# A change to a kernel

A Trainium2 kernel in raw Bass. Each change is traced through the code before it is run; then its result is given, and at the end why.

## The inputs

From the reference program:

~~~python
D_MODEL = 1024
BATCH = 1
SEQ = 512
DEPTH = 1
CHUNK = 64
Q_BLOCK = 128
MEM_LEN = 256
MIX_WIDTH = D_MODEL
FOX_WIDTH = MIX_WIDTH // 2
FOX_HEAD_DIM = 64
FOX_HEADS = FOX_WIDTH // FOX_HEAD_DIM
GLA_WIDTH = MIX_WIDTH - FOX_WIDTH
GLA_HEADS = 4
GLA_VALUE_DIM = GLA_WIDTH // GLA_HEADS
GLA_KEY_DIM = GLA_VALUE_DIM // 2
GLA_KEY_WIDTH = GLA_HEADS * GLA_KEY_DIM
GLA_GATE_RANK = 16
GLA_TAU = 16.0
XATTN_HEADS = 4
XATTN_HEAD_DIM = D_MODEL // XATTN_HEADS
D_FF = 4 * D_MODEL
EPS = 1e-6
IN_SIZES = (FOX_WIDTH, FOX_WIDTH, FOX_WIDTH, FOX_HEADS,
            GLA_KEY_WIDTH, GLA_KEY_WIDTH, GLA_WIDTH, GLA_GATE_RANK, GLA_WIDTH)
IN_WIDTH = sum(IN_SIZES)
HEAD_DIM = 64
DA_HEADS = 8
DA_V_DIM = 2 * HEAD_DIM
NSA_HEADS = 16
NSA_GROUPS = 2
NSA_HPG = NSA_HEADS // NSA_GROUPS
CMP_BLOCK = 32
CMP_STRIDE = 16
CMP_HIDDEN = 256
SLC_BLOCK = 64
SLC_TOPN = 16
WIN = 512
SLC_Q_BLOCK = 64
D_FF_2 = 2816
ROPE_THETA = 10000.0
NEG_INF = -1e30
FORCE_SCORE = 1e9
NSA_GATE_W = 3 * NSA_HEADS
def setup_inputs(seed=0):
    out = dict(first_inputs(seed))
    for name, value in second_inputs(seed + 1).items():
        if name != "x":
            out[name + "_2"] = value
    return out
def setup_inputs(seed=0):
    import zlib
    import numpy as np
    out = dict(_drawn_inputs(seed))
    spreads = {}
    factors = {'norm_mix_g': 2.891,
     'fox_b_f': 3.05,
     'fox_q_norm_g': 8.0,
     'fox_k_norm_g': 8.0,
     'gla_b_gate': 8.0,
     'gla_out_norm_g': 6.88,
     'norm_xattn_g': 8.0,
     'norm_mem_g': 8.0,
     'xattn_q_norm_g': 8.0,
     'xattn_k_norm_g': 8.0,
     'norm_mlp_g': 3.374,
     'ffn1_norm_2': 4.391,
     'mix_norm_2': 3.837,
     'da_head_norm_2': 35.056,
     'cmp_pos_2': 24.956,
     'ffn2_norm_2': 13.514}
    for name, (base, spread) in spreads.items():
        noise = np.random.default_rng([zlib.crc32(name.encode()), seed]).standard_normal(out[name].shape)
        drawn = base * np.exp(spread * noise) if base else spread * noise
        out[name] = __import__('jax').numpy.asarray(drawn.astype(out[name].dtype))
    for name, factor in factors.items():
        out[name] = (out[name] * factor).astype(out[name].dtype)
    return out
~~~

## The kernel

This version passes the check below. Parts that the changes do not touch are left out, as marked.

~~~python
from contextlib import ExitStack
import numpy as np
import concourse.bass as bass
from concourse import mybir
ALU = mybir.AluOpType
ACT = mybir.ActivationFunctionType
F32 = mybir.dt.float32
F32R = mybir.dt.float32r
AX = mybir.AxisListType
PART = 128
T, M, D = 512, 256, 1024
KT = D // PART
PC = 256
QT = T // PART
HALF = 64
D_FF, D_FF2 = 4096, 2816
CMP_L, CMP_S = 32, 16
NCMP = (T - CMP_L) // CMP_S + 1
# ... lines 19 to 23 left out
W1_COL, at = {}, 0
for name_, width_ in (("fq", 512), ("fk", 512), ("fv", 512), ("ff", 8), ("gqk", 512), ("gv", 512), ("glr", 16), ("gr", 512)):
    W1_COL[name_] = at
    at += width_
W2_COL, at = {}, 0
for name_, width_ in (("q", 1024), ("k", 1024), ("v", 1024), ("nq", 1024), ("kv", 768), ("gate", 48), ("ga", 1024), ("gb", 1024)):
# ... lines 30 to 36 stand in the diff
    P0[name_] = at
    at += count_
PANELS = at
ROWS, at = {}, 0
for name_, count_ in (("norm_mix_g", 8), ("norm_xattn_g", 8), ("norm_mem_g", 8), ("norm_mlp_g", 8),
                      ("ffn1_norm_2", 8), ("mix_norm_2", 8), ("ffn2_norm_2", 8), ("final_norm_2", 8),
                      ("gla_out_norm_g", 4), ("da_head_norm_2", 8), ("gla_b_gate", 2), ("xattn_q_norm_g", 2),
                      ("xattn_k_norm_g", 2), ("fox_q_norm_g", 1), ("fox_k_norm_g", 1), ("cmp_pos_2", 32)):
    ROWS[name_] = at
    at += count_
NROWS = at
# ... lines 48 to 107 left out
CONSTS, CAT = constants()
N_ROW_LOADS = len(ROWS) + 2
def build(nc, d, out):
    ctx = ExitStack()
    with ctx:
        def sb(name, shape, dt=F32):
            return ctx.enter_context(nc.sbuf_tensor(name, shape, dt))
        def sem(name):
            return ctx.enter_context(nc.semaphore(name))
        h = sb("h", [PART, KT, T])
        xh = sb("xh", [PART, KT, T], F32R)
        xl = sb("xl", [PART, KT, T], F32R)
        ah = sb("ah", [PART, KT, T], F32R)
        al = sb("al", [PART, KT, T], F32R)
        raw = sb("raw", [PART, 2, KT, PC])
        wh = sb("wh", [PART, 2, KT, PC], F32R)
        wl = sb("wl", [PART, 2, KT, PC], F32R)
        cst = sb("cst", [PART, CONSTS.shape[1]])
        gT = sb("gT", [PART, NROWS])
        foxb = sb("foxb", [8, 1])
        lam = sb("lam", [PART, 4])
# ... lines 129 to 152 left out
        def bank(name):
            return ctx.enter_context(nc.psum_tensor(name, [PART, 512], F32))
        pl = [bank("lin0"), bank("lin1")]
        ps = [bank("score0"), bank("score1")]
        pt = [bank("turned0"), bank("turned1")]
        po = [bank("mix0"), bank("mix1")]
        def c_(name, n, rows=PART):
            return cst[0:rows, CAT[name]:CAT[name] + n]
        ident = c_("ident", PART)
        ones = c_("ones", PART)
        eps = c_("eps", 1)
        def gcol(name, k):
            return gT[:, ROWS[name] + k:ROWS[name] + k + 1]
        ld_const, ld_rows, ld_x, ld_mem, ld_late = sem("ld_const"), sem("ld_rows"), sem("ld_x"), sem("ld_mem"), sem("ld_late")
        raw_in = [sem("raw_in0"), sem("raw_in1")]
        hi_done, conv_done = sem("hi_done"), sem("conv_done")
        lin_done = sem("lin_done")
        lin_freed = [sem("lin_freed0"), sem("lin_freed1")]
        st_t, st_c = sem("st_t"), sem("st_c")
        nm_sq, nm_ac, nm_mm, nm_std, nm_rs, nm_xn, nm_hi, nm_lo = (sem("nm_" + n) for n in ("sq", "ac", "mm", "std", "rs", "xn", "hi", "lo"))
        hn_mm, hn_std, hn_rs, hn_out = (sem("hn_" + n) for n in ("mm", "std", "rs", "out"))
        ls_a, ls_v = sem("ls_a"), sem("ls_v")
        at_st, at_ks = sem("at_st"), sem("at_ks")
        at_s, at_m, at_p, at_t, at_pt, at_o, at_r, at_cf, at_of = (sem("at_" + n) for n in ("s", "m", "p", "t", "pt", "o", "r", "cf", "of"))
        cs_a, cs_m, cs_s = sem("cs_a"), sem("cs_m"), sem("cs_s")
        fin_n, fin_ss, fin_std, fin_rs = sem("fin_n"), sem("fin_ss"), sem("fin_std"), sem("fin_rs")
        fin_t, fin_g, fin_hi, fin_read = sem("fin_t"), sem("fin_g"), sem("fin_hi"), sem("fin_read")
        rp_t, rp_a, rp_b = sem("rp_t"), sem("rp_a"), sem("rp_b")
        gl_g, gl_st, gl_v, gl_kt, gl_kn, gl_a, gl_at, gl_i, gl_s, gl_oi, gl_on, gl_sv, gl_hi = (
            sem("gl_" + n) for n in ("g", "st", "v", "kt", "kn", "a", "at", "i", "s", "oi", "on", "sv", "hi"))
        ml_u, ml_hi, ml_lo = sem("ml_u"), sem("ml_hi"), sem("ml_lo")
        lam_s, lam_p, lam_d = sem("lam_s"), sem("lam_p"), sem("lam_d")
# ... lines 185 to 190 stand in the diff
        A = Arena()
        x_in, mem_in, rows_in, lp_in = A(QT, D), A(M // PART, D), A(PART), A(4, HALF)
        A = Arena()
# ... lines 194 to 197 left out
        A = Arena()
        SM, PB, PTs = A(2, T), A(2, T), A(2, T)
        att_end = A.at
        A = Arena(att_end)
        X_on = A(2, QT, PART)
# ... lines 203 to 209 stand in the diff
        G_z, G_e = A(2, T), A(2, T)
        G_b = A(2, T)
        G_dec = A(2, T // HALF)
# ... lines 213 to 217 left out
        G_lr = [x[0:16, KT - 1, :] for x in (ah, al)]
        A = Arena(att_end)
# ... lines 220 to 225 left out
        A = Arena(N_end)
        E_t, E_u = A(2, T), A(2, T)
        A = Arena(att_end)
# ... lines 229 to 231 left out
        A = Arena(att_end)
# ... lines 233 to 240 left out
        S_h1 = A(2, 2, 2 * NCMP)
        assert A.at <= AW, A.at
        S_sg = PB
        S_x2 = S_q
# ... lines 245 to 252 stand in the diff
        w_out, w_out2 = tiles(d["w_out"]), tiles(d["w_out_2"][0])
        xwq, xwkv, xwo = tiles(d["xattn_wq"]), tiles(d["xattn_wkv"]), tiles(d["xattn_wo"])
# ... lines 255 to 257 left out
        cw1 = [tiles(d["cmp_w1_2"][0, a]) for a in range(2)]
        block = ctx.enter_context(nc.Block())
# ... lines 260 to 265 stand in the diff
                if name in ("fox_q_norm_g", "fox_k_norm_g"):
                    for a in range(2):
                        sp.dma_start(rows_in[r:r + 1, a * HALF:(a + 1) * HALF], v.rearrange("(a n) -> a n", a=1)).then_inc(ld_rows, 16)
                        n_rows += 1
                    continue
                if name == "cmp_pos_2":
# ... lines 272 to 276 left out
                else:
                    v = v.rearrange("(k p) -> k p", p=PART)
# ... lines 279 to 285 stand in the diff
            sp.dma_start(lp_in[0:1], d["da_lambda_2"]).then_inc(ld_late, 16)
            def load(p, s, src):
                if not (isinstance(p, int) and p < 2):
                    sp.wait_ge(conv_done, p - 1)
                    sp.sem_inc(go_sp, 1)
                sp.dma_start(raw[:, s, 0:src.shape[1], 0:src.shape[2]], src).then_inc(raw_in[s], 16)
            def run(p0, n, w, col, rows=KT):
                if n <= 2:
                    for j in range(n):
                        load(p0 + j, (p0 + j) % 2, w[:, 0:rows, col + j * PC:col + (j + 1) * PC])
                    return
# ... lines 297 to 310 stand in the diff
            run(P0["wout"], 4, w_out, 0)
            run(P0["xk"], 8, xwkv, 0)
            run(P0["xq"], 4, xwq, 0)
            run(P0["xo"], 4, xwo, 0)
            with sp.Fori(0, D_FF // D) as r:
                for j in range(4):
                    load(r * 8 + (P0["mlp"] + j), (P0["mlp"] + j) % 2, mw1[:, :, bass.ds(r * D + j * PC, PC)])
                for j in range(4):
                    load(r * 8 + (P0["mlp"] + 4 + j), (P0["mlp"] + j) % 2, mw2[:, bass.ds(r * KT, KT), j * PC:(j + 1) * PC])
# ... lines 320 to 349 left out
            sp.wait_ge(lin_freed[1], P0["kv"])
            w2 = d["cmp_w2_2"][0].rearrange("a (c p) e -> a p c e", p=PART)
            for a in range(2):
                sp.dma_start(S_w2k[:, :, a * HALF:(a + 1) * HALF], w2[0]).then_inc(ld_late, 16)
            sp.dma_start(S_w2v, w2[1]).then_inc(ld_late, 16)
# ... lines 355 to 363 left out
        def _(pool):
            small = P0["small"]
# ... lines 366 to 388 left out
        def _(pe):
# ... lines 390 to 401 left out
            def panel_t(p, s, act, n=T, kt=KT, m=PART, each=None, paired=False):
                pe.wait_ge(conv_done, p + 1)
                if paired:
                    begin(p, 0)
                    begin(p, 1)
                    for k in range(kt):
                        each(k)
                        for c in range(2):
                            cols = slice(c * PART, (c + 1) * PART)
                            mm = product(pl[c][:, 0:n], (wh[:, s, k, cols], wl[:, s, k, cols]), (act[0][:, k, 0:n], act[1][:, k, 0:n]), k == 0, k == kt - 1)
                            if k == kt - 1:
                                mm.then_inc(lin_done, 1)
                    return
                for c in range(2):
                    begin(p, c)
                    mc = m if isinstance(m, int) else m[c]
                    for k in range(kt):
                        if each and c == 0:
                            each(k)
                        cols = slice(c * PART, c * PART + mc)
                        mm = product(pl[c][0:mc, 0:n], (wh[:, s, k, cols], wl[:, s, k, cols]),
                                     (act[0][:, k, 0:n], act[1][:, k, 0:n]), k == 0, k == kt - 1)
                    mm.then_inc(lin_done, 1)
# ... lines 425 to 437 left out
            X, Y = (xh, xl), (ah, al)
            def normed(call):
                return lambda k: pe.wait_ge(nm_lo, 8 * NORM[call] + k + 1)
            def mean(call, n=T):
                pe.wait_ge(nm_ac, 7 * NORM[call] + 7)
                if NORM[call]:
                    pe.wait_ge(nm_std, NORM[call])
                nc.tensor.matmul(po[0][:, 0:n], ones, N_acc[:, 0:n], start=True, stop=True).then_inc(nm_mm, 1)
# ... lines 446 to 482 left out
            def turn_back(F, src, at=0):
                f = at % 2
                pe.wait_ge(fin_read, F - 1)
                for t in range(QT):
                    mm = nc.tensor.transpose(pt[f][:, t * PART:(t + 1) * PART], src[:, t, :], ident)
                mm.then_inc(fin_t, 1)
            pe.wait_ge(ld_const, 16)
            pe.wait_ge(ld_rows, 16 * N_ROW_LOADS)
            nc.tensor.transpose(pt[0][:, 0:NROWS], rows_in[0:NROWS, :], cst[0:NROWS, CAT["ident"]:CAT["ident"] + NROWS]).then_inc(st_t, 1)
# ... lines 492 to 497 stand in the diff
                src = x_in if g < 9 else mem_in
                k = (g - 1) % KT
# ... lines 500 to 509 stand in the diff
                for a, sq in enumerate(tile_sq):
                    mm = nc.tensor.matmul(po[j % 2][:, 0:sq.shape[-1]], lhs, sq, start=(a == 0), stop=(a == len(tile_sq) - 1))
                mm.then_inc(hn_mm, 1)
# ... lines 513 to 528 stand in the diff
                pe.wait_ge(fin_read, i * 2 + F0["fox"])
                U = i * NG + U0["fox"]
                groups(U, causal_groups(lambda pr, a, tok: X_q[:, 2 * pr + a, tok], lambda pr, a, nk: X_k[:, 2 * pr + a, 0:nk],
                                        lambda pr, a, b: X_v[:, b, bass.ds(i * (2 * PART) + (pr * PART + a * HALF), HALF)], HALF))
# ... lines 533 to 536 left out
            p = P0["gqk"]
# ... lines 538 to 636 left out
            with pe.Fori(0, D_FF // D) as r:
                for j in range(4):
                    panel_t(r * 8 + (P0["mlp"] + j), (P0["mlp"] + j) % 2, X, each=normed("mlp"), paired=j == 0)
                for j in range(4):
                    panel_t(r * 8 + (P0["mlp"] + 4 + j), (P0["mlp"] + j) % 2, Y,
                            each=(lambda k: pe.wait_ge(ml_lo, r * 8 + (MLP0["mlp"] + k + 1))) if j == 0 else None)
            def ffn(name):
                mean(name)
                p0, m0 = P0[name], MLP0[name]
                with pe.Fori(0, 2) as r:
                    for j in range(8):
                        panel_t(r * 12 + (p0 + j), (p0 + j) % 2, X, each=normed(name), paired=j == 0)
                    for j in range(4):
                        panel_t(r * 12 + (p0 + 8 + j), (p0 + j) % 2, Y,
                                each=(lambda k: pe.wait_ge(ml_lo, r * 8 + (m0 + k + 1))) if j == 0 else None)
# ... lines 652 to 696 left out
            for br in range(2):
                q = p + 1 + br
                pe.wait_ge(conv_done, q + 1)
# ... lines 700 to 702 left out
                mm.then_inc(lin_done, 1)
# ... lines 704 to 708 left out
            for a in range(2):
                for part in range(2):
                    q = P0["cmp"] + 2 * a + part
                    pe.wait_ge(conv_done, q + 1)
                    for c in range(2):
                        if part == 0:
                            begin(q, c)
                        if part == 0 and c == 0:
                            pe.wait_ge(cb_lo, 2 * a + 2)
                        for k in range(KT):
# ... lines 719 to 725 stand in the diff
            pe.wait_ge(ld_late, 16 * 6)
            pe.wait_ge(kd, 2)
            for c in range(2):
                mm = nc.tensor.matmul(po[0][:, 0:2 * NCMP], S_w2k[:, c, :], S_h1[:, 0, c, :], start=(c == 0), stop=(c == 1))
            mm.then_inc(cb_o, 1)
            for g in range(2):
                for c in range(2):
                    mm = nc.tensor.matmul(po[1][0:NCMP, g * HALF:(g + 1) * HALF], S_h1[:, 1, c, g * NCMP:(g + 1) * NCMP], S_w2v[:, c, :],
# ... lines 734 to 736 left out
            with pe.Fori(0, 2) as g:
                kv = bass.ds(g, 1)
# ... lines 739 to 765 left out
            for j in range(4):
                panel_t(P0["wout2"] + j, (P0["wout2"] + j) % 2, Y, each=lambda k: pe.wait_ge(mg_lo, k + 1), paired=j == 0)
# ... lines 768 to 778 left out
        def _(act):
# ... lines 780 to 783 left out
            def tile(p, c):
                act.wait_ge(lin_done, p * 2 + (c + 1))
# ... lines 786 to 790 left out
            def squares(name, src, ready, n=T):
                call = NORM[name]
                for k in range(KT):
                    ready(k)
                    if k >= 2:
                        act.wait_ge(nm_ac, 7 * call + max(k - 2, 1))
                    elif call:
                        act.wait_ge(nm_ac, 7 * call)
                    nc.scalar.activation(N_sq[:, k % 2, 0:n], src[:, k, 0:n], ACT.Square).then_inc(nm_sq, 1)
            def mean(name, n=T):
                act.wait_ge(nm_mm, NORM[name] + 1)
                nc.scalar.activation(N_std[:, 0:n], po[0][:, 0:n], ACT.Sqrt, bias=eps, scale=1.0 / D).then_inc(nm_std, 1)
            def norm_high(name, dst, n=T, after=None):
                if after:
                    act.wait_ge(lin_done, 2 * after)
                for k in range(KT):
                    act.wait_ge(nm_xn, 8 * NORM[name] + k + 1)
                    nc.scalar.activation(dst[:, k, 0:n], N_xn[:, k % 2, 0:n], ACT.Copy).then_inc(nm_hi, 1)
            def norm(name, ready, dst=xh):
                squares(name, h, ready)
                mean(name)
                if dst is not None:
                    norm_high(name, dst)
            def after(p0):
                return lambda k: act.wait_ge(lin_freed[k % 2], p0 + k // 2 + 1)
            def groups(U, gs):
                n = len(gs)
                for s in range(n + 2):
# ... lines 819 to 834 left out
                    if j >= 0:
# ... lines 836 to 839 left out
                        nc.scalar.activation(PTs[:, j % 2, 0:w], pt[j % 2][:, 0:w], ACT.Copy).then_inc(at_pt, 1)
# ... lines 841 to 846 left out
            def finish(F, dst, at=0):
                act.wait_ge(fin_t, F + 1)
                act.sem_inc(go_act, 1)
                nc.scalar.activation(dst, pt[at % 2][:, :], ACT.Copy).then_inc(fin_hi, 1)
# ... lines 851 to 883 stand in the diff
            tile(p, 1)
            nc.scalar.activation(G_lr[0], pl[1][0:16, :], ACT.Copy).then_inc(gl_hi, 1)
            act.wait_ge(lin_freed[0], p + 1)
            nc.scalar.activation(X_e[0:8, :], X_z[0:8, :], ACT.Abs).then_inc(ls_a, 1)
            act.wait_ge(ls_a, 1)
# ... lines 889 to 894 stand in the diff
                act.sem_inc(go_act, 1)
                for pr in range(2):
                    for a in range(2):
                        src = X_qk[a * HALF:(a + 1) * HALF, bass.ds(i * 2 + (4 + pr), 1), :].rearrange("p a n -> p (a n)")
                        op = nc.scalar.activation(X_k[0:HALF, 2 * pr + a, :], src, ACT.Copy)
                op.then_inc(at_ks, 1)
                groups(i * NG + U0["fox"], causal_groups())
                for pr in range(2):
                    finish(i * 2 + (F0["fox"] + pr), dyn(ah, i * 2 + pr), pr)
            for a in range(2):
                act.wait_ge(gl_g, a + 1)
                nc.scalar.activation(G_z[:, a, :], po[a][:, :], ACT.Identity, bias=gcol("gla_b_gate", a)).then_inc(ls_a, 1)
# ... lines 907 to 911 left out
            nc.scalar.activation(G_e, G_e, ACT.Ln, bias=c_("one", 1)).then_inc(ls_a, 1)
# ... lines 913 to 923 left out
            for j in range(2):
                for c in range(2):
                    p = P0["gv"] + j
                    tile(p, c)
                    nc.scalar.activation(G_v[:, 2 * c:2 * c + 2, j * PC:(j + 1) * PC], pl[c][:, :].rearrange("p (a n) -> p a n", a=2),
                                         ACT.Copy).then_inc(lin_freed[c], 1)
# ... lines 930 to 932 left out
            with act.Fori(0, QT) as i:
                act.wait_ge(gl_i, i * 2 + 2)
                act.sem_inc(go_act, 1)
                nc.scalar.activation(G_vs, dyn(G_v, i), ACT.Copy).then_inc(gl_v, 1)
# ... lines 937 to 1017 left out
            def da_parts(it):
                for pr in range(2):
                    act.wait_ge(fin_g, it * 2 + (4 + pr + 1))
                    act.sem_inc(go_act, 1)
                    nc.scalar.activation(dyn(ah, it * 2 + pr), D_g[:, pr, :], ACT.Copy).then_inc(fin_hi, 1)
            with act.Fori(0, 2) as r:
                for e in range(2):
# ... lines 1025 to 1034 left out
                    for c in range(2):
                        tile(p + 2, c)
                        act.sem_inc(go_act, 1)
                        nc.scalar.activation(D_V[:, 2 * c:2 * c + 2, :], pl[c][:, :].rearrange("p (a n) -> p a n", a=2), ACT.Copy).then_inc(lin_freed[c], 1)
# ... lines 1039 to 1049 left out
            def gates(p0):
                with act.Fori(0, 4) as i:
                    for c in range(2):
# ... lines 1053 to 1055 left out
                        nc.scalar.activation(S_sg[:, c, :], pl[c][:, :], ACT.Sigmoid).then_inc(lin_freed[c], 1)
            gates(P0["mda"])
            p = P0["kv"]
            for a in range(2):
                tile(p, a)
                for g in range(2):
                    r = slice(g * HALF, (g + 1) * HALF)
# ... lines 1063 to 1068 stand in the diff
                nc.scalar.activation(S_v[:, br], pl[1][:, :].rearrange("p (a n) -> p a n", a=QT), ACT.Copy).then_inc(lin_freed[1], 1)
            for c in range(2):
                tile(p + 3, c)
# ... lines 1072 to 1082 stand in the diff
                    nc.scalar.activation(S_h1[:, a, c, :], pl[c][:, 0:2 * NCMP], ACT.Gelu_apprx_tanh).then_inc(lin_freed[c], 1)
            act.wait_ge(cb_o, 1)
            act.wait_ge(zero_s, 3)
            for a in range(2):
                half = slice(a * HALF, (a + 1) * HALF)
                op = nc.scalar.activation(S_kc[half, :, a * CKEY:a * CKEY + NCMP], po[0][half, 0:2 * NCMP].rearrange("p (g n) -> p g n", g=2), ACT.Copy)
# ... lines 1089 to 1108 left out
            act.wait_ge(lin_done, 2 * P0["wout2"])
            for k in range(KT):
                act.wait_ge(mg_t, 2 + k + 1)
                nc.scalar.activation(ah[:, k, :], S_mg[:, k, :], ACT.Copy).then_inc(mg_hi, 1)
            ffn("ffn2", P0["wout2"])
            norm("final", after(P0["ffn2"] + 30), dst=None)
            for g in range(2 * QT):
                act.wait_ge(out_t, g + 1)
# ... lines 1117 to 1122 stand in the diff
            dve.sem_inc(fin_read, FINIT)
            dve.sem_inc(ml_u, 2)
            dve.sem_inc(ml_lo, 2)
            dve.sem_inc(mg_t, 2)
            causal = c_("causal", T)
            def dyn(buf, e):
                return buf[:, bass.ds(e, 1), :].rearrange("p a n -> p (a n)")
            def tile(p, c):
                dve.wait_ge(lin_done, p * 2 + (c + 1))
            def low(dst, full, hi, done):
                nc.vector.tensor_tensor(dst, full, hi.bitcast(F32), ALU.subtract).then_inc(done, 1)
            def accumulate(name, k, n=T):
                call = NORM[name]
                dve.wait_ge(nm_sq, 8 * call + k + 1)
                if k == 1 and call:
                    dve.wait_ge(nm_rs, call)
                if k > 1:
                    dve.wait_ge(nm_ac, 7 * call + k - 1)
                nc.vector.tensor_tensor(N_acc[:, 0:n], N_sq[:, 0, 0:n] if k == 1 else N_acc[:, 0:n], N_sq[:, k % 2, 0:n], ALU.add).then_inc(nm_ac, 1)
            def norm(name, gain, src=h, n=T, dst=(xh, xl)):
                call = NORM[name]
                if name != "mem":
                    norm_root(name, n)
                dve.wait_ge(nm_rs, call + 1)
                for k in range(KT):
                    o = F_out[:, k, 0:n] if dst is None else N_xn[:, k % 2, 0:n]
                    if dst is not None and k >= 2:
                        dve.wait_ge(nm_lo, 8 * call + k - 1)
                    nc.vector.scalar_tensor_tensor(o, src[:, k, 0:n], gcol(gain, k), N_rs[:, 0:n], ALU.mult, ALU.mult).then_inc(nm_xn, 1)
                    if dst is not None and k:
                        norm_low(call, k - 1, n, dst)
                if dst is not None:
                    norm_low(call, KT - 1, n, dst)
            def norm_root(name, n):
# ... lines 1157 to 1159 left out
                nc.vector.reciprocal(N_rs[:, 0:n], N_std[:, 0:n]).then_inc(nm_rs, 1)
# ... lines 1161 to 1170 left out
            def add(p, c, hk, scale):
                tile(p, c)
                if scale == 1.0:
                    nc.vector.tensor_tensor(hk, pl[c][:, :], hk, ALU.add).then_inc(lin_freed[c], 1)
                else:
                    nc.vector.scalar_tensor_tensor(hk, pl[c][:, :], scale, hk, ALU.mult, ALU.add).then_inc(lin_freed[c], 1)
            def groups(U, gs, out, coefs=None):
                n = len(gs)
                for s in range(n + 3):
# ... lines 1180 to 1185 left out
                    if 0 <= j < n and "cmp" in gs[j]:
                        nc.vector.tensor_reduce(rsum[:, gs[j]["at"][0]:gs[j]["at"][1]], PB[:, j % 2, 0:gs[j]["w"]].rearrange("p (u k) -> p u k", k=CKEY),
                                                AX.X, ALU.add).then_inc(cs_s, 1)
# ... lines 1189 to 1194 left out
                    if 0 <= j < n:
                        if "cmp" in gs[j]:
                            dve.wait_ge(cs_s, gs[j]["cmp"] + 1)
                            dve.sem_inc(go_dve, 1)
                        lo, hi = gs[j]["at"]
                        nc.vector.reciprocal(rinv[:, lo:hi], rsum[:, lo:hi]).then_inc(at_r, 1)
# ... lines 1201 to 1217 left out
                                                       for m, (_, _, t, col) in enumerate(g)]), at=(at, at + len(g))))
                    at += len(g)
                return gs
# ... lines 1221 to 1226 stand in the diff
                                               scalar=0.0, op0=ALU.mult, op1=ALU.add, accum_out=lam[0:1, a:a + 1]).then_inc(lam_s, 1)
            dve.wait_ge(lam_s, 3)
# ... lines 1229 to 1250 stand in the diff
            nc.vector.scalar_tensor_tensor(X_z[0:8, :], X_z[0:8, :], 0.0, X_e[0:8, :], ALU.min, ALU.subtract).then_inc(ls_v, 1)
            dve.wait_ge(ls_v, 1)
            nc.vector.tensor_tensor_scan(X_c[0:8, :], c_("ones", T, 8), X_z[0:8, :], 0.0, ALU.mult, ALU.add).then_inc(ls_v, 1)
            dve.wait_ge(ls_v, 2)
            dve.wait_ge(kd, 1)
            for a in range(4):
# ... lines 1257 to 1262 stand in the diff
                dve.sem_inc(go_dve, 1)
                for n in range(4):
                    a = n % 2
                    src = X_qk[a * HALF:(a + 1) * HALF, bass.ds(i * 2 + n // 2, 1), :].rearrange("p a n -> p (a n)")
                    nc.vector.tensor_copy(X_q[0:HALF, n, :], src)
                    rows = slice(HALF, HALF + 8)
                    pick = cst[rows, bass.ds(i * 4 + (CAT["sel"] + n), 1)]
                    op = nc.vector.tensor_scalar(X_q[rows, n, :], cst[rows, CAT["ones"]:CAT["ones"] + T], pick, None, ALU.mult)
# ... lines 1271 to 1284 left out
            for a in range(2):
                nc.vector.tensor_tensor_scan(G_b[:, a, :], c_("chunk", T), G_z[:, a, :], 0.0, ALU.mult, ALU.add).then_inc(ls_v, 1)
# ... lines 1287 to 1290 left out
            for c in range(2):
                dve.wait_ge(lin_freed[c], P0["gqk"] + 1)
            dve.wait_ge(ls_a, 9)
            nc.vector.scalar_tensor_tensor(G_qk[:, 0:2, :], G_qk[:, 0:2, :], float(HALF) ** -0.5, G_e, ALU.mult, ALU.mult).then_inc(ls_v, 1)
            for c in range(2):
                dve.wait_ge(lin_freed[c], P0["gqk"] + 2)
            dve.wait_ge(ls_a, 11)
            nc.vector.tensor_tensor(G_ke, G_ke, G_qk[:, 2:4, :], ALU.mult).then_inc(ls_v, 1)
            dve.wait_ge(ls_a, 12)
            dve.wait_ge(ls_v, 10)
            nc.vector.tensor_tensor(G_qk[:, 2:4, :], G_qk[:, 2:4, :], G_e, ALU.mult).then_inc(ls_v, 1)
            dve.wait_ge(ls_v, 11)
            for c in range(2):
                dve.wait_ge(lin_freed[c], P0["wout"])
# ... lines 1305 to 1442 left out
            with dve.Fori(0, 2) as r:
                for e in range(2):
# ... lines 1445 to 1452 left out
                    da_rope(it, 0, D_raw[:, 0:2], ps, add_q).then_inc(rp_b, 1)
                    dve.wait_ge(rp_b, it + 1)
                    da_rope(it, 1, D_raw[:, 2:4], po,
                            lambda c: nc.vector.tensor_tensor(D_k[:, c, :], D_raw[:, 2 + c, :], D_t[:, c, :], ALU.add)).then_inc(at_st, 1)
                    U = it * NG + U0["da"]
                    gs = causal_groups()
                    def coef_da(j):
                        if CAUSAL_GROUPS[j][0][1]:
                            lo, hi = gs[j]["at"]
                            nc.vector.tensor_scalar(coef[:, lo:hi], rinv[:, lo:hi], lam[:, 3:4], None, ALU.mult).then_inc(at_cf, 1)
# ... lines 1463 to 1479 left out
                    nc.vector.reciprocal(hinv[:], hstd[:]).then_inc(fin_n, 1)
                    dve.wait_ge(fin_n, it + (4 + 1))
                    on = D_on.rearrange("p a t n -> p (a t) n")
                    nc.vector.tensor_tensor(on, on, hinv[:].unsqueeze(2).to_broadcast([PART, 2 * QT, PART]), ALU.mult).then_inc(fin_rs, 1)
                da_parts(r * 2 + 1)
            def merge(p0, adds):
                with dve.Fori(0, 4) as i:
                    for c in range(2):
# ... lines 1488 to 1494 left out
                        nc.vector.tensor_tensor(SM[:, c, :] if adds else mg, pl[c][:, :], S_sg[:, c, :], ALU.mult).then_inc(lin_freed[c], 1)
                        if adds:
# ... lines 1497 to 1502 stand in the diff
                dve.wait_ge(lin_freed[0], p + 2 + br)
                nc.vector.tensor_tensor(S_kr[:, br, :], S_kraw[:, br, :], cos, ALU.mult)
                dve.wait_ge(rp_t, R0["kv"] + br + 1)
                op = nc.vector.tensor_tensor(parts[br], po[br][:, :], sin, ALU.mult)
            op.then_inc(rp_a, 1)
            dve.wait_ge(rp_a, RA0["kv"] + 1)
            for br in range(2):
                op = nc.vector.tensor_tensor(S_kr[:, br, :], S_kr[:, br, :], parts[br], ALU.add)
# ... lines 1511 to 1517 left out
            for c in range(2):
                dve.wait_ge(lin_freed[c], p + 4)
# ... lines 1520 to 1536 stand in the diff
            dve.wait_ge(zero_s, 4)
            dve.wait_ge(cb_k, 2)
            cmpm = c_("cmpmask", QT * 2 * CKEY)
            def ns_parts(it):
                for pr in range(2):
                    finish(it * 2 + (F0["ns"] + pr), dyn(ah, it * 2 + pr), dyn(al, it * 2 + pr), pr)
            with dve.Fori(0, 2) as g:
                for e in range(2):
# ... lines 1545 to 1548 left out
                    for c in range(2):
# ... lines 1550 to 1552 left out
                        nc.vector.tensor_tensor(SM[:, c, :], po[c][:, :], sin, ALU.mult).then_inc(rp_a, 1)
# ... lines 1554 to 1559 left out
                    nc.vector.tensor_copy(S_gs, S_gate[:, :, bass.ds(g * 24 + 12 * e, 12)]).then_inc(at_st, 1)
                    dve.wait_ge(at_st, it + (A0["ns"] + 1))
                    dve.sem_inc(go_dve, 1)
                    def cmp_scores(s):
# ... lines 1564 to 1567 left out
                        nc.vector.tensor_tensor(sm, ps[s % 2][:, 0:w], cmpm, ALU.add).then_inc(cs_a, 1)
                        dve.wait_ge(cs_a, n + 1)
                        dve.sem_inc(go_dve, 1)
                        nc.vector.tensor_reduce(top, tiles_, AX.X, ALU.max).then_inc(cs_m, 1)
                        dve.wait_ge(cs_m, n + 1)
                        dve.sem_inc(go_dve, 1)
                        nc.vector.tensor_tensor(tiles_, tiles_, top.unsqueeze(2).to_broadcast([PART, 2 * QT, CKEY]), ALU.subtract).then_inc(at_m, 1)
# ... lines 1575 to 1628 left out
~~~

## The check

Each version is built for the chip and then run in the instruction-level simulator with its race detector on. The run must end, and the outputs must be finite and agree with the reference within bounds. A version can fail by a data race, a semaphore race, a deadlock, NaN or inf, wrong values, a read of memory that it has not written, or a refusal by the build. The simulator fills memory that was never written with NaN and refuses most reads of bytes that still belong to an earlier tile. The race detector takes semaphore waits and drains, with what follows from them, as order. Queue order serves between TensorE's matmuls and transposes, except in the row-tile case below; on another engine it does not order a compute instruction's write after an earlier compute instruction's read, whatever the distance. It also counts as data races, when nothing orders them, two engines on one PSUM bank and 32-partition quadrant, reads included; two matmuls from different row tiles of one tiling mode into one bank and quadrant; and two Pool instructions in which different Q7 cores both read or both write the same 16 partitions, the cores being counted from each operand's start partition. A wait on an engine's compute instruction covers its earlier compute instructions. Most reads of SBUF or PSUM bytes last written under another tensor's name are refused, padding included.

## Change 1, to the kernel above

~~~diff
--- before.py
+++ after.py
@@ -30,7 +30,7 @@
     W2_COL[name_] = at
     at += width_
 P0, at = {}, 0
-for name_, count_ in (("fqk", 4), ("fv", 2), ("small", 1), ("gqk", 2), ("gv", 2), ("gr", 2), ("wout", 4),
+for name_, count_ in (("small", 1), ("fqk", 4), ("fv", 2), ("gqk", 2), ("gv", 2), ("gr", 2), ("wout", 4),
                       ("xk", 4), ("xv", 4), ("xq", 4), ("xo", 4), ("mlp", 32), ("ffn1", 34),
                       ("da", 12), ("mda", 8), ("kv", 4), ("cmp", 4), ("nq", 4),
                       ("mnsa", 8), ("wout2", 4), ("ffn2", 34)):
@@ -185,6 +185,7 @@
         mg_sg, mg_t, mg_hi, mg_lo = sem("mg_sg"), sem("mg_t"), sem("mg_hi"), sem("mg_lo")
         cb_f, cb_hi, cb_lo, cb_o, cb_k = (sem("cb_" + n) for n in ("f", "hi", "lo", "o", "k"))
         kd = sem("kd")
+        raw_zero = sem("raw_zero")
         go_sp, go_pool, go_pe, go_act, go_dve = sem("go_sp"), sem("go_pool"), sem("go_pe"), sem("go_act"), sem("go_dve")
         zero_s = sem("zero_s")
         out_t, out_c, out_d = sem("out_t"), sem("out_c"), sem("out_d")
@@ -203,7 +204,7 @@
         X_q, X_k = A(4, T), A(4, T)
         X_qk, X_v = A(8, T), A(QT, FOX)
         X_z, X_e = (X_on[:, a].rearrange("p a b -> p (a b)") for a in range(2))
-        X_c = SM[:, 0]
+        X_c = X_q[:, 0, :]
         H_sq, H_std, H_rs = SM, PB, PTs
         assert A.at <= AW - KT * M
         A = Arena()
@@ -245,8 +246,8 @@
         S_bf = SM
         S_kr = PTs
         S_kraw = PB
-        B_h = ah[:, 0:2, :].rearrange("p a b -> p (a b)")[:, 0:16 * 2 * NCMP].rearrange("p (j g n) -> p j g n", j=16, g=2)
-        B_l = al[:, 0:2, :].rearrange("p a b -> p (a b)")[:, 0:16 * 2 * NCMP].rearrange("p (j g n) -> p j g n", j=16, g=2)
+        B_h, B_l = ([x[:, 2 * a:2 * a + 2, :].rearrange("p a b -> p (a b)")[:, 0:16 * 2 * NCMP].rearrange("p (j g n) -> p j g n", j=16, g=2)
+                     for a in range(2)] for x in (ah, al))
         def tiles(w):
             return w.rearrange("(q p) n -> p q n", p=PART)
         w_in, w_in2 = tiles(d["w_in"]), tiles(d["w_in_2"][0])
@@ -260,6 +261,7 @@
         @block.sync
         def _(sp):
             sp.dma_start(cst[:], d["consts"]).then_inc(ld_const, 16)
+            sp.dma_start(x_in, d["x"][0].rearrange("(t p) n -> p t n", p=PART)).then_inc(ld_x, 16)
             n_rows = 0
             for name, r in ROWS.items():
                 v = d[name]
@@ -279,7 +281,6 @@
                 sp.dma_start(rows_in[r:r + v.shape[0], :], v).then_inc(ld_rows, 16)
                 n_rows += 1
             assert n_rows == N_ROW_LOADS
-            sp.dma_start(x_in, d["x"][0].rearrange("(t p) n -> p t n", p=PART)).then_inc(ld_x, 16)
             sp.dma_start(mem_in, d["mem"][0].rearrange("(t p) n -> p t n", p=PART)).then_inc(ld_mem, 16)
             sp.dma_start(foxb[:], d["fox_b_f"].rearrange("(n a) -> n a", a=1)).then_inc(ld_late, 16)
             sp.dma_start(gate2[:], d["gla_w_gate2"]).then_inc(ld_late, 16)
@@ -297,14 +298,14 @@
                 with sp.Fori(0, n // 2) as i:
                     for j in range(2):
                         load(i * 2 + (p0 + j), (p0 + j) % 2, w[:, 0:rows, bass.ds(i * (2 * PC) + (col + j * PC), PC)])
+            p = P0["small"]
+            sp.wait_ge(raw_zero, 1)
+            sp.dma_start(raw[:, p % 2, :, 0:8], w_in[:, :, W1_COL["ff"]:W1_COL["ff"] + 8]).then_inc(raw_in[p % 2], 16)
+            sp.wait_ge(raw_in[p % 2], 16 * (p // 2 + 1))
+            sp.dma_start(raw[:, p % 2, :, PART:PART + 16], w_in[:, :, W1_COL["glr"]:W1_COL["glr"] + 16]).then_inc(raw_in[p % 2], 16)
             run(P0["fqk"], 2, w_in, W1_COL["fq"])
             run(P0["fqk"] + 2, 2, w_in, W1_COL["fk"])
             run(P0["fv"], 2, w_in, W1_COL["fv"])
-            p = P0["small"]
-            sp.wait_ge(conv_done, p - 1)
-            sp.dma_start(raw[:, p % 2, :, 0:8], w_in[:, :, W1_COL["ff"]:W1_COL["ff"] + 8]).then_inc(raw_in[p % 2], 16)
-            sp.wait_ge(raw_in[p % 2], 16 * (p // 2 + 1))
-            sp.dma_start(raw[:, p % 2, :, PART:PART + 16], w_in[:, :, W1_COL["glr"]:W1_COL["glr"] + 16]).then_inc(raw_in[p % 2], 16)
             run(P0["gqk"], 2, w_in, W1_COL["gqk"])
             run(P0["gv"], 2, w_in, W1_COL["gv"])
             run(P0["gr"], 2, w_in, W1_COL["gr"])
@@ -492,6 +493,7 @@
             pe.wait_ge(ld_x, 16)
             for g in range(1, 17):
                 if g == 9:
+                    mean("mix")
                     pe.wait_ge(ld_mem, 16)
                 if g >= 2:
                     pe.wait_ge(st_c, g - 1)
@@ -500,10 +502,6 @@
                 for t in range(src.shape[1]):
                     mm = nc.tensor.transpose(pt[g % 2][:, t * PART:(t + 1) * PART], src[:, t, k * PART:(k + 1) * PART], ident)
                 mm.then_inc(st_t, 1)
-            pe.wait_ge(lam_s, 5)
-            nc.tensor.matmul(ps[0][:, 0:1], cst[0:1, CAT["ones"]:CAT["ones"] + PART], lam[0:1, 2:3], start=True, stop=True).then_inc(lam_p, 1)
-            mean("mix")
-            pe.wait_ge(lam_d, 1)
             def head_sums(j, tile_sq, lhs):
                 if j >= 2:
                     pe.wait_ge(hn_std, j - 1)
@@ -513,16 +511,20 @@
             def fox_sums(p):
                 for c in range(2):
                     pe.wait_ge(lin_freed[c], p + 1)
-                    head_sums(2 * p + c, [H_sq[:, c, :]], c_("block", PART))
-            for p in range(P0["fv"]):
-                panel_t(p, p % 2, X, each=normed("mix"), paired=p == 0)
-                if p:
+                    head_sums(2 * (p - P0["fqk"]) + c, [H_sq[:, c, :]], c_("block", PART))
+            p = P0["small"]
+            panel_t(p, p % 2, X, m=(8, 16), each=normed("mix"))
+            for p in range(P0["fqk"], P0["fv"]):
+                panel_t(p, p % 2, X)
+                if p > P0["fqk"]:
                     fox_sums(p - 1)
             for p in range(P0["fv"], P0["fv"] + 2):
                 panel_n(p, p % 2, X)
                 if p == P0["fv"]:
                     fox_sums(p - 1)
-            panel_t(P0["small"], P0["small"] % 2, X, m=(8, 16))
+            pe.wait_ge(lam_s, 5)
+            nc.tensor.matmul(ps[0][:, 0:1], cst[0:1, CAT["ones"]:CAT["ones"] + PART], lam[0:1, 2:3], start=True, stop=True).then_inc(lam_p, 1)
+            pe.wait_ge(lam_d, 1)
             with pe.Fori(0, 2) as i:
                 pe.wait_ge(at_st, i + (A0["fox"] + 1))
                 pe.wait_ge(at_ks, i + (A0["fox"] + 1))
@@ -719,7 +721,7 @@
                             j = part * KT + k
                             cols = slice(c * PART, (c + 1) * PART)
                             mm = product(pl[c][:, 0:2 * NCMP], (wh[:, q % 2, k, cols], wl[:, q % 2, k, cols]),
-                                         (B_h[:, j].rearrange("p g n -> p (g n)"), B_l[:, j].rearrange("p g n -> p (g n)")), j == 0, j == 15)
+                                         (B_h[a][:, j].rearrange("p g n -> p (g n)"), B_l[a][:, j].rearrange("p g n -> p (g n)")), j == 0, j == 15)
                         mm.then_inc(lin_done, 1)
             for c in range(2):
                 pe.wait_ge(lin_freed[c], P0["cmp"] + 4)
@@ -851,33 +853,20 @@
             act.wait_ge(st_t, 1)
             nc.scalar.activation(gT[:], pt[0][:, 0:NROWS], ACT.Copy).then_inc(st_c, 1)
             for g in range(1, 17):
+                if g == 9:
+                    squares("mix", h, lambda k: act.wait_ge(st_c, k + 2))
+                    mean("mix")
                 act.wait_ge(st_t, g + 1)
                 dst, n = (h[:, g - 1, :], T) if g < 9 else (memT[:, g - 9, :], M)
                 nc.scalar.activation(dst, pt[g % 2][:, 0:n], ACT.Copy).then_inc(st_c, 1)
+            norm_high("mix", xh)
             act.wait_ge(lam_s, 2)
             nc.scalar.activation(lam[0:1, 0:2], lam[0:1, 0:2], ACT.Exp).then_inc(lam_s, 1)
-            norm("mix", lambda k: act.wait_ge(st_c, 17))
             def root(j, std, n, width):
                 act.wait_ge(hn_mm, j + 1)
                 if j >= 2:
                     act.wait_ge(hn_rs, j - 1)
                 nc.scalar.activation(std[:, j % 2, 0:n], po[j % 2][:, 0:n], ACT.Sqrt, bias=eps, scale=1.0 / width).then_inc(hn_std, 1)
-            for p in range(P0["small"]):
-                for c in range(2):
-                    tile(p, c)
-                    if p < P0["fv"]:
-                        k = 2 * p + c
-                        nc.scalar.activation(X_qk[:, k, :], pl[c][:, :], ACT.Copy)
-                        if k >= 2:
-                            act.wait_ge(hn_mm, k - 1)
-                        nc.scalar.activation(H_sq[:, c, :], pl[c][:, :], ACT.Square).then_inc(lin_freed[c], 1)
-                    else:
-                        j = p - P0["fv"]
-                        nc.scalar.activation(X_v[:, 2 * c:2 * c + 2, j * PC:(j + 1) * PC], pl[c][:, :].rearrange("p (a n) -> p a n", a=2),
-                                             ACT.Copy).then_inc(lin_freed[c], 1)
-                if 1 <= p <= P0["fv"]:
-                    for c in range(2):
-                        root(2 * (p - 1) + c, H_std, T, HALF)
             p = P0["small"]
             act.wait_ge(ld_late, 16 * 3)
             evac(p, 0, X_z[0:8, :], ACT.Identity, rows=8, bias=foxb[:, 0:1])
@@ -889,6 +878,22 @@
             nc.scalar.activation(X_e[0:8, :], X_e[0:8, :], ACT.Exp, scale=-1.0).then_inc(ls_a, 1)
             act.wait_ge(ls_a, 2)
             nc.scalar.activation(X_e[0:8, :], X_e[0:8, :], ACT.Ln, bias=c_("one", 1, 8)).then_inc(ls_a, 1)
+            for p in range(P0["fqk"], P0["fv"] + 2):
+                for c in range(2):
+                    tile(p, c)
+                    if p < P0["fv"]:
+                        k = 2 * (p - P0["fqk"]) + c
+                        nc.scalar.activation(X_qk[:, k, :], pl[c][:, :], ACT.Copy)
+                        if k >= 2:
+                            act.wait_ge(hn_mm, k - 1)
+                        nc.scalar.activation(H_sq[:, c, :], pl[c][:, :], ACT.Square).then_inc(lin_freed[c], 1)
+                    else:
+                        j = p - P0["fv"]
+                        nc.scalar.activation(X_v[:, 2 * c:2 * c + 2, j * PC:(j + 1) * PC], pl[c][:, :].rearrange("p (a n) -> p a n", a=2),
+                                             ACT.Copy).then_inc(lin_freed[c], 1)
+                if P0["fqk"] < p <= P0["fv"]:
+                    for c in range(2):
+                        root(2 * (p - 1 - P0["fqk"]) + c, H_std, T, HALF)
             act.wait_ge(hn_out, 8)
             with act.Fori(0, 2) as i:
                 act.wait_ge(at_s, i * NG + U0["fox"])
@@ -1063,6 +1068,9 @@
                     nc.scalar.activation(S_x2[0:HALF, 2 * a + g, :], pl[a][r, :], ACT.Copy)
                     op = nc.scalar.activation(S_x2[HALF:PART, 2 * a + g, 0:T - 1], pl[a][r, 1:T], ACT.Copy)
                 op.then_inc(lin_freed[a], 1)
+            for j in range(4):
+                act.wait_ge(cb_f, j + 1)
+                nc.scalar.activation(B_h[j // 2][:, :, j % 2, :], S_bf[:, j % 2, 0:16 * NCMP].rearrange("p (j n) -> p j n", j=16), ACT.Copy).then_inc(cb_hi, 1)
             for br in range(2):
                 evac(p + 1 + br, 0, S_kraw[:, br, :])
                 tile(p + 1 + br, 1)
@@ -1072,11 +1080,6 @@
                 nc.scalar.activation(S_gate[:, 2 * c:2 * c + 2, :], pl[c][:, 0:96].rearrange("p (a n) -> p a n", a=2),
                                      ACT.Sigmoid).then_inc(lin_freed[c], 1)
             for a in range(2):
-                for g in range(2):
-                    j = 2 * a + g
-                    act.wait_ge(cb_f, j + 1)
-                    act.wait_ge(lin_done, 2 * (P0["cmp"] + 2 * a))
-                    nc.scalar.activation(B_h[:, :, g, :], S_bf[:, g, 0:16 * NCMP].rearrange("p (j n) -> p j n", j=16), ACT.Copy).then_inc(cb_hi, 1)
                 for c in range(2):
                     tile(P0["cmp"] + 2 * a + 1, c)
                     act.sem_inc(lin_freed[c], 1)
@@ -1117,6 +1120,7 @@
                 nc.scalar.activation(O_nat[:, g // 2, (g % 2) * 512:(g % 2 + 1) * 512], pt[g % 2][:, :], ACT.Copy).then_inc(out_c, 1)
         @block.vector
         def _(dve):
+            nc.vector.memset(raw[:, P0["small"] % 2], 0.0).then_inc(raw_zero, 1)
             dve.sem_inc(at_m, UINIT)
             dve.sem_inc(at_r, UINIT)
             dve.sem_inc(at_of, UINIT)
@@ -1221,6 +1225,9 @@
             def finish(F, dst_h, dst_l, at=0):
                 dve.wait_ge(fin_hi, F + 1)
                 low(dst_l, pt[at % 2][:, :], dst_h, fin_read)
+            for k in range(1, KT):
+                accumulate("mix", k)
+            norm("mix", "norm_mix_g")
             dve.wait_ge(ld_late, 16 * 3)
             for a in range(2):
                 nc.vector.tensor_tensor_reduce(out=lp_in[0:1, 2 * a, :], in0=lp_in[0:1, 2 * a, :], in1=lp_in[0:1, 2 * a + 1, :], scale=1.0,
@@ -1229,22 +1236,9 @@
             nc.vector.tensor_tensor(lam[0:1, 2:3], lam[0:1, 0:1], lam[0:1, 1:2], ALU.subtract).then_inc(lam_s, 1)
             dve.wait_ge(lam_s, 4)
             nc.vector.tensor_scalar(lam[0:1, 2:3], lam[0:1, 2:3], -1.0, -LAM_INIT, ALU.mult, ALU.add).then_inc(lam_s, 1)
-            dve.wait_ge(lam_p, 1)
-            nc.vector.tensor_copy(lam[:, 3:4], ps[0][:, 0:1]).then_inc(lam_d, 1)
-            for k in range(1, KT):
-                accumulate("mix", k)
-            norm("mix", "norm_mix_g")
             for x in (X_q, X_k):
                 op = nc.vector.memset(x[HALF:PART], 0.0)
             op.then_inc(kd, 1)
-            for j in range(8):
-                dve.wait_ge(hn_std, j + 1)
-                if j >= 2:
-                    dve.wait_ge(hn_out, j - 1)
-                nc.vector.reciprocal(H_rs[:, j % 2, :], H_std[:, j % 2, :]).then_inc(hn_rs, 1)
-                dve.wait_ge(hn_rs, j + 1)
-                nc.vector.scalar_tensor_tensor(X_qk[:, j, :], X_qk[:, j, :], gcol("fox_q_norm_g" if j < 4 else "fox_k_norm_g", 0), H_rs[:, j % 2, :],
-                                               ALU.mult, ALU.mult).then_inc(hn_out, 1)
             dve.wait_ge(gl_hi, 1)
             low(G_lr[1], pl[1][0:16, :], G_lr[0], lin_freed[1])
             dve.wait_ge(ls_a, 3)
@@ -1257,6 +1251,16 @@
                 op = nc.vector.tensor_copy(X_k[HALF:HALF + 8, a, :], X_c[0:8, :])
             op.then_inc(ls_v, 2)
             dve.wait_ge(ls_v, 4)
+            for j in range(8):
+                dve.wait_ge(hn_std, j + 1)
+                if j >= 2:
+                    dve.wait_ge(hn_out, j - 1)
+                nc.vector.reciprocal(H_rs[:, j % 2, :], H_std[:, j % 2, :]).then_inc(hn_rs, 1)
+                dve.wait_ge(hn_rs, j + 1)
+                nc.vector.scalar_tensor_tensor(X_qk[:, j, :], X_qk[:, j, :], gcol("fox_q_norm_g" if j < 4 else "fox_k_norm_g", 0), H_rs[:, j % 2, :],
+                                               ALU.mult, ALU.mult).then_inc(hn_out, 1)
+            dve.wait_ge(lam_p, 1)
+            nc.vector.tensor_copy(lam[:, 3:4], ps[0][:, 0:1]).then_inc(lam_d, 1)
             dve.wait_ge(hn_out, 8)
             with dve.Fori(0, 2) as i:
                 dve.wait_ge(at_s, i * NG + U0["fox"])
@@ -1497,6 +1501,18 @@
                             dve.wait_ge(lin_freed[c], p + 1)
                             nc.vector.tensor_tensor(mg, mg, SM[:, c, :], ALU.add).then_inc(mg_t, 1)
             merge(P0["mda"], False)
+            for a in range(2):
+                dve.wait_ge(lin_freed[a], P0["kv"] + 1)
+                for g in range(2):
+                    j = 2 * a + g
+                    if j >= 2:
+                        dve.wait_ge(cb_lo, j - 1)
+                    src = bass.AP(S_x2.tensor, S_x2.offset + j * T, [list(S_x2.ap[0]), [2, 16], [CMP_S, NCMP]])
+                    pos = gT[:, ROWS["cmp_pos_2"] + a * 16:ROWS["cmp_pos_2"] + (a + 1) * 16].unsqueeze(2).to_broadcast([PART, 16, NCMP])
+                    bf = S_bf[:, g, 0:16 * NCMP].rearrange("p (j n) -> p j n", j=16)
+                    nc.vector.tensor_tensor(bf, src, pos, ALU.add).then_inc(cb_f, 1)
+                    dve.wait_ge(cb_hi, j + 1)
+                    low(B_l[a][:, :, g, :], bf, B_h[a][:, :, g, :], cb_lo)
             p = P0["kv"]
             parts = (S_qr[:, 0, :], S_qr[:, 1, :])
             for br in range(2):
@@ -1520,17 +1536,6 @@
             nc.vector.tensor_scalar(S_gate[:, 0, 0:48:3], S_gate[:, 0, 0:48:3], c_("cmpany", 1), None, ALU.mult)
             nc.vector.memset(S_kc, 0.0)
             nc.vector.memset(S_vc, 0.0).then_inc(zero_s, 2)
-            for a in range(2):
-                for g in range(2):
-                    j = 2 * a + g
-                    if j >= 2:
-                        dve.wait_ge(cb_lo, j - 1)
-                    src = bass.AP(S_x2.tensor, S_x2.offset + j * T, [list(S_x2.ap[0]), [2, 16], [CMP_S, NCMP]])
-                    pos = gT[:, ROWS["cmp_pos_2"] + a * 16:ROWS["cmp_pos_2"] + (a + 1) * 16].unsqueeze(2).to_broadcast([PART, 16, NCMP])
-                    bf = S_bf[:, g, 0:16 * NCMP].rearrange("p (j n) -> p j n", j=16)
-                    nc.vector.tensor_tensor(bf, src, pos, ALU.add).then_inc(cb_f, 1)
-                    dve.wait_ge(cb_hi, j + 1)
-                    low(B_l[:, :, g, :], bf, B_h[:, :, g, :], cb_lo)
             dve.wait_ge(zero_s, 3)
             dve.wait_ge(cb_lo, 4)
             nc.vector.memset(S_q, 0.0).then_inc(zero_s, 1)
~~~

### Trace

1. The diff, hunk by hunk.
- P0: "small" becomes panel 0, fqk 1..4, fv 5..6 (before: fqk 0..3, fv 4..5, small 6); gqk stays 7.
- New semaphore `raw_zero`.
- `X_c` moves from `SM[:, 0]` to `X_q[:, 0, :]`.
- `B_h`, `B_l` become lists: a uses columns 2a..2a+1 of `ah`, `al`.
- SP: `x_in` load moves up; the two small loads come first, behind `raw_zero`.
- PE: `mean("mix")` at g == 9; small panel first; `fox_sums` index shifted; lam matmul into `ps[0]` after fv; `B_h[a]`.
- ACT: `squares`/`mean` at g == 9; small block before the fqk loop; `B_h` copies earlier, without the `lin_done` wait.
- DVE: memset of `raw[:, 0]`; mix norm before lam; head-norm loop and lam copy after the scan; `bf` loop right after `merge(P0["mda"], False)`.

2. Weight slots. Is slot 0 zeroed before its loads? `sp.wait_ge(raw_zero, 1)` orders both DMAs after the memset, and `raw_in[0] >= 16` orders the second after the first. Slot 0 reaches 32 for panel 0. `load(1, ...)` skips the wait since p < 2, and slot 1 has no earlier user; `load(2, ...)` waits `conv_done >= 1`. The Pool block reads `small = P0["small"]`, but its waits on `raw_in` are left out, so they are not judged.

3. Start-up cycle? PE at g == 9 waits `nm_ac >= 7`. ACT at g == 9 runs `squares`, waiting `st_c >= k + 2`: k = 0 needs 2, k = 7 needs 9. Its own copies (gT plus g = 1..8) give 9. DVE now starts with `accumulate("mix", 1..7)`, which yields `nm_ac` = 7. PE then raises `nm_mm`, ACT takes the root, and PE goes on with `st_c >= 8`. The chain only moves forward. `lam_s`: DVE gives 2 after `norm`, ACT gives the third after `norm_high`, DVE reaches 5 without any PE wait. PE's `lam_d` wait needs DVE's head loop, which needs `fox_sums(4)`, issued before the lam matmul. No cycle here.

4. Head sums. p = 1: c = 0 waits `lin_freed[0] >= 2`, j = 0. Panel 0 gives one count per side (`evac` on side 0, `low(G_lr[1], ...)` on side 1), so count 2 is panel 1's Square. p = 4: j = 6, 7. ACT `root` runs j = 0, 1 at p = 2 and j = 6, 7 at p = 5 = `P0["fv"]`. The indices agree. `head_sums(0)` rewrites `po[0]` after ACT's `mean` read it; the wait on `lin_freed[0]` is on a later ACT instruction and covers that read.

5. Why `X_c` moved: `H_sq` is `SM`, and the scan now runs while ACT writes `H_sq`. The new home is `X_q[0:8, 0, :]`. Who else touches it? The memset writes `x[HALF:PART]`, other partitions. The fox loop writes `X_q[0:HALF, 0, :]` on DVE after the copies that read `X_c`. Those copies end in `op.then_inc(ls_v, 2)`, followed by `dve.wait_ge(ls_v, 4)`, which orders the later write. The copy has one SBUF input, same form as before, legal on VectorE.

6. Arena aliasing at start-up. `x_in, mem_in, rows_in, lp_in` come from a fresh `Arena()`: in floats per partition x_in is 0..4096, mem_in 4096..6144, rows_in 6144..6272, lp_in 6272..6528. The attention arena starts afresh too: SM, PB, PTs fill 0..3072, `X_on` 3072..4096 (X_z 3072..3584, X_e 3584..4096), `X_q` 4096..6144, `X_k` 6144..8192. So `X_q` lies on `mem_in`, `X_k` on `rows_in` and `lp_in`. The Arena class is left out; this takes it as a plain bump from 0, as `A.at` and `att_end` indicate.

7. Does `memset(X_q[HALF:PART])` wait for PE's transposes of `mem_in` (g = 9..16)? Before the change, `norm("mix")` came just ahead of it and sat behind ACT's `st_c >= 17`. Now DVE's `norm_low` waits on ACT's `norm_high`, placed after the g loop with its `st_t >= 17` wait; those lines are left out. The printed chain suffices: `dve.wait_ge(lam_s, 3)` needs ACT's Exp, which follows `act.wait_ge(st_t, 17)`. All transposes are complete by then, `rows_in` included. `lp_in` lies on partition 0, the memset on 64..127, the `X_k` copies on 64..71. Ordered or disjoint.

8. Norm buffers. `N_sq`, `N_acc`, `N_std` are laid out in the left-out lines 194 to 197 and are now written at g == 9, before `mem_in` is transposed. Before, `squares` waited `st_c >= 17`. With a fresh arena, N_sq (1024), N_acc, N_std, N_rs (512 each) and N_xn (1024) would need at most 3584 floats, inside x_in's 4096, but the layout is not printed. For x_in itself: ACT's first Square follows `st_t >= 9`, so every x transpose is done. DVE's writes follow through `nm_sq`. `X_z` and `X_e` are written after `tile(0, ·)`, which follows `nm_lo` = 8.

9. `pl[1]` for panel 0: ACT reads, raises `gl_hi`; DVE waits, reads, frees. PE's `begin` is left out. `G_lr` now stays live in `ah[0:16, 7]` from panel 0; fox `finish` writes `ah` columns 0..3 only.

10. `B_h`. Each takes 16·2·31 = 992 of 1024 floats; a = 1 uses columns 2..3, so the WAR against the a = 0 matmuls is gone with its wait. Is `ah` still read by earlier matmuls? ACT's copy follows `tile(kv, 1)`, `lin_done >= 2·kv + 2`, which covers all mda matmuls. DVE's `B_l` write follows `lin_freed[a] >= kv + 1` and `cb_hi`. Writer before reader: PE waits `cb_lo >= 2a + 2`.

11. `bf` lies in `SM`, written after `merge`. With `adds` False the product goes to `mg`, so this merge does not touch `SM`. j = 0, 1 write different halves; j = 2 waits `cb_lo >= 1`, j = 3 waits `cb_lo >= 2`, each after the `low` and ACT copy that read that half. Earlier attention readers of `SM` precede the kv panel, which `lin_freed` covers. Can the count `kv + 1` be met by another increment? DVE's own last merge step gives count kv; the next is ACT's `S_x2` copy. Column T−1 of the upper half of `S_x2` is unwritten; the largest index read is 2·15 + 16·30 = 510, below 511. ACT and DVE alternate `cb_f`, `cb_hi` without a cycle; PE only stalls on `lin_freed`. `S_kraw` is `PB` and `S_kr` is `PTs`, apart from `SM`; `parts` and `S_x2` keep their order, reads of `S_x2` now earlier.

12. Weighing. No printed line shows a certain fault. The riskiest new access is the DVE memset and scan into `X_q` over `mem_in`, closed by `dve.wait_ge(lam_s, 3)` behind ACT's `st_t >= 17`. Open points are the unprinted norm layout and Pool counts. The version should pass.

Verdict before the run: it passes the check (chance of passing: 77 in 100).

### Result

The version passed the check.

## Why change 1 passed

A near version read memory that it had not written, or went out of bounds:

~~~text
RuntimeError: Attempt to read data for sbuf tensor raw (id: 11) accessed memory that's partially uninitialized
~~~

From that version to this one (the hunks that bear on the fault; 7 others are left out):

~~~diff
--- before.py
+++ after.py
@@ -186,4 +186,5 @@
         cb_f, cb_hi, cb_lo, cb_o, cb_k = (sem("cb_" + n) for n in ("f", "hi", "lo", "o", "k"))
         kd = sem("kd")
+        raw_zero = sem("raw_zero")
         go_sp, go_pool, go_pe, go_act, go_dve = sem("go_sp"), sem("go_pool"), sem("go_pe"), sem("go_act"), sem("go_dve")
         zero_s = sem("zero_s")
@@ -299,4 +300,5 @@
                         load(i * 2 + (p0 + j), (p0 + j) % 2, w[:, 0:rows, bass.ds(i * (2 * PC) + (col + j * PC), PC)])
             p = P0["small"]
+            sp.wait_ge(raw_zero, 1)
             sp.dma_start(raw[:, p % 2, :, 0:8], w_in[:, :, W1_COL["ff"]:W1_COL["ff"] + 8]).then_inc(raw_in[p % 2], 16)
             sp.wait_ge(raw_in[p % 2], 16 * (p // 2 + 1))
@@ -1119,4 +1121,5 @@
         @block.vector
         def _(dve):
+            nc.vector.memset(raw[:, P0["small"] % 2], 0.0).then_inc(raw_zero, 1)
             dve.sem_inc(at_m, UINIT)
             dve.sem_inc(at_r, UINIT)
~~~

The weak place is slot 0 of `raw`. The change makes "small" panel 0, and its two DMAs write only `raw[:, p % 2, :, 0:8]` and `raw[:, p % 2, :, PART:PART + 16]`, 24 of the 256 columns. In the kernel before the change the same loads were panel 6, and panels 0, 2 and 4 had already filled slot 0 at full width. As first user of the slot, the small panel finds 232 columns never written.

`nc.vector.memset(raw[:, P0["small"] % 2], 0.0).then_inc(raw_zero, 1)` writes the whole slot, and `sp.wait_ge(raw_zero, 1)` keeps both DMAs behind it, so the zeros cannot land on the weights. Whatever width the reader takes, the bytes are written.

The near version lacks the memset, the semaphore and the wait, and stops on "sbuf tensor raw" being "partially uninitialized". The message shows the rule, which holds for most reads: a read that spans unwritten bytes is refused. The message does not name the reader. It is likely the conversion of the slot into `wh` and `wl`, whose lines are left out. `panel_t(..., m=(8, 16))` uses only the 24 loaded columns, so the spare ones likely never reach a result; the near version on a chip is not run.

The trace in hindsight. Step 2 came closest to deciding it: it ordered both DMAs behind the memset through `raw_zero`. It never said why the memset is needed, namely 24 of 256 columns loaded into a slot with no earlier writer, and step 12 ranked `X_q` over `mem_in` as the riskiest access instead.

Among the steps resting on left-out lines or a guess: 2 (Pool waits), 6 (`Arena` as a bump from 0), 8 (norm layout, `NORM["mix"]` taken as 0), 9 (`begin`), 11 (the `lin_freed` counts of `merge`). The pass settles, for the simulator, the doubts on the Pool counts and on the norm buffers written at g == 9.

To carry over. When a reorder makes a partly loaded panel the first user of a staging slot, count the columns its DMAs write against the width the slot's reader takes. Check that some write, ordered before the slot's reader, and before the loads if it also covers their columns, covers the columns that earlier panels used to fill and the reader still takes.
